# A change to a kernel

A Trainium2 kernel in raw Bass. Each change is traced through the code before it is run; then its result is given, and at the end why.

## The inputs

From the reference program:

~~~python
D_MODEL = 1024
BATCH = 1
SEQ = 1024
DEPTH = 1
DEC_BATCH = 8
DEC_SEQ = 4
PAST_LEN = 512
PAGE_SIZE = 128
HEAD_DIM = 64
A_HEADS = 8
A_WIDTH = A_HEADS * HEAD_DIM
CHUNK = 128
B_HEADS = 8
B_KV_HEADS = 4
B_WIDTH = B_HEADS * HEAD_DIM
KV_WIDTH = B_KV_HEADS * HEAD_DIM
MIX_WIDTH = A_WIDTH + B_WIDTH
IDX_HEADS = 4
IDX_DIM = 64
TOPK_MAX = 256
Q_BLOCK = 128
ROPE_THETA = 500000.0
ROT_DIM = HEAD_DIM // 4
ATTN_SCALE = HEAD_DIM ** -0.5
N_GROUPS = 4
EXPERTS_PER_GROUP = 8
N_EXPERTS = N_GROUPS * EXPERTS_PER_GROUP
TOP_K_EXPERTS = 2
D_EXPERT = 512
DEEPNORM_ALPHA = (2.0 * DEPTH) ** 0.25
DEEPNORM_BETA = (8.0 * DEPTH) ** -0.25
LN_EPS = 1e-5
S_AU = A_WIDTH
S_AV = S_AU + A_WIDTH
S_Q = S_AV + B_WIDTH
S_K = S_Q + KV_WIDTH
S_V = S_K + KV_WIDTH
S_QI = S_V + IDX_HEADS * IDX_DIM
S_KI = S_QI + IDX_DIM
IN_WIDTH = S_KI + IDX_HEADS
IN_SPLITS = (S_AU, S_AV, S_Q, S_K, S_V, S_QI, S_KI)
kernel_name = 'hymba_gmlp_dsa_hmoe_step'
~~~

The reference program's inputs, by name, type and shape:

~~~text
x_prompt: float32 [1, 1024, 1024]
x_sample: float32 [8, 4, 1024]
cache_k: float32 [1, 40, 128, 4, 64]
cache_v: float32 [1, 40, 128, 4, 64]
cache_kidx: float32 [1, 40, 128, 64]
page_table: int32 [8, 4]
c_prompt: float32 [1, 1024]
c_sample: float32 [8, 1024]
w_ada: float32 [1, 1024, 6144]
b_ada: float32 [1, 6144]
w_in: float32 [1, 1024, 2372]
a_ln_g: float32 [1, 8, 64]
a_ln_b: float32 [1, 8, 64]
w_spatial: float32 [1, 8, 128, 128]
b_spatial: float32 [1, 8, 128]
w_out: float32 [1, 1024, 1024]
ln1_g: float32 [1, 1024]
ln1_b: float32 [1, 1024]
w_group_router: float32 [1, 1024, 4]
w_expert_router: float32 [1, 1024, 4, 8]
w_gate: float32 [1, 32, 1024, 512]
w_up: float32 [1, 32, 1024, 512]
w_down: float32 [1, 32, 512, 1024]
ln2_g: float32 [1, 1024]
ln2_b: float32 [1, 1024]
~~~

## The kernel

This version passes the check below. Parts that the changes do not touch are left out, as marked.

~~~python
from contextlib import ExitStack
import numpy as np
import concourse.bass as bass
from concourse import mybir
F32 = mybir.dt.float32
I32 = mybir.dt.int32
U32 = mybir.dt.uint32
ALU = mybir.AluOpType
ACT = mybir.ActivationFunctionType
AX = mybir.AxisListType.X
P = 128
D = 1024
DC = D // P
SEQ = 1024
SEQS, DSEQ = 8, 4
# ... lines 16 to 21 left out
PAST, PAGE = 512, 128
NPG = PAST // PAGE
TOPK_P, TOPK_S = 256, (PAST + DSEQ) // 4
# ... lines 25 to 31 left out
NEG_MASK = -1.0e30
# ... lines 33 to 37 left out
SEARCH = 32
# ... lines 39 to 42 left out
def constants():
# ... lines 44 to 55 left out
    c = {
# ... lines 57 to 72 left out
        "one": np.ones((P, 1)),
        "minushalf": np.full((P, 16), -0.5),
    }
    c["halvings"] = np.broadcast_to(2.0 ** (1 - np.arange(SEARCH + 1))[None], (P, SEARCH + 1))
# ... lines 77 to 84 left out
def step_kernel(nc, a, outs):
# ... lines 86 to 102 left out
    with ExitStack() as keep, ExitStack() as tail:
# ... lines 104 to 113 left out
        def c(name, r=P):
            n, w = at[name]
            return consts[0][0:r, n:n + w] if n < early else consts[1][0:r, n - early:n - early + w]
# ... lines 117 to 121 left out
        mixa = sb(tail, "mixa", [P, 4, TOK])
        bias_at = [P * (t * (t + 1) // 2 - 3) for t in range(TILES)]
        bias = sb(tail, "bias", [P, bias_at[TILES - 1] + P * TILES])
        qi_s = sb(tail, "qi_s", [HD, IH, NS])
        w_i = sb(tail, "w_i", [P, TILES + 1, IH])
        above = sb(tail, "above", [P, SEQ], mybir.dt.int8)
        near = sb(tail, "near", [P, SEQ], mybir.dt.int8)
        steps_ = sb(tail, "steps_", [P, 2, SEARCH + 1])
        low = sb(tail, "low", [P, 2])
        cand = sb(tail, "cand", [P, 2])
        under = sb(tail, "under", [P, 2])
        miss = sb(tail, "miss", [P, 2])
        nabove = sb(tail, "nabove", [P, 2])
        cT = sb(tail, "cT", [P, DC, 1 + SEQS])
        s_cand = sem(tail, "s_cand")
        s_under = sem(tail, "s_under")
        def score_of(b):
            return bias[:, bias_at[b]:bias_at[b] + (b + 1) * P]
        def search_begin(dve, v, then, m):
            for k in range(2):
                b = 2 * m + k
                score = score_of(b)
                diag = score[:, b * P:(b + 1) * P]
                then(v.tensor_reduce(low[:, k:k + 1], score, AX, ALU.max, apply_absolute_value=True))
                then(v.scalar_tensor_tensor(out=diag, in0=c("later"), scalar=NEG_INADM, in1=diag, op0=ALU.mult, op1=ALU.add))
            then(v.tensor_scalar(low[:, :].bitcast(I32), low[:, :].bitcast(I32), 0x7F800000, None, ALU.bitwise_and))
            for k in range(2):
                then(v.tensor_scalar(steps_[:, k, :], c("halvings"), low[:, k:k + 1], None, ALU.mult))
            then(v.tensor_scalar(low[:, :], steps_[:, :, 0], -1.0, None, ALU.mult))
            v.tensor_tensor(cand[:, :], low[:, :], steps_[:, :, 0], ALU.add).then_inc(s_cand, 1)
            dve.wait_ge(s_cand, SEARCH * (m - 1) + 1)
        def search_count(dve, v, then, m):
            na, nb = (2 * m + 1) * P, (2 * m + 2) * P
            bound = float(nb - 2 * TOPK_P + 1)
            then(v.tensor_scalar(above[:, 0:na], score_of(2 * m), cand[:, 0:1], bound - (na - TOPK_P), ALU.is_lt, ALU.add,
                                 accum_out=under[:, 0:1]))
        def search_step(dve, v, then, m, i):
            bound = float((2 * m + 2) * P - 2 * TOPK_P + 1)
            dve.wait_ge(s_under, SEARCH * (m - 1) + i + 1)
            then(v.tensor_scalar(miss[:, :], under[:, :], bound, -BIG, ALU.is_gt, ALU.mult))
            then(v.tensor_tensor(miss[:, :], cand[:, :], miss[:, :], ALU.add))
            then(v.tensor_tensor(low[:, :], low[:, :], miss[:, :], ALU.max))
            if i + 1 < SEARCH:
                v.tensor_tensor(cand[:, :], low[:, :], steps_[:, :, i + 1], ALU.add).then_inc(s_cand, 1)
                dve.wait_ge(s_cand, SEARCH * (m - 1) + i + 2)
        def search_count_act(act, s, m, i):
            b = 2 * m + 1
            keys = (b + 1) * P
            act.wait_ge(s_cand, SEARCH * (m - 1) + i + 1)
            s.activation(near[:, 0:keys], bias[:, bias_at[b]:bias_at[b] + keys], ACT.Sign, bias=cand[:, 1:2], scale=-1.0,
                         accum_out=under[:, 1:2]).then_inc(s_under, 1)
        def search_end(dve, v, then, m):
            then(v.tensor_tensor(cand[:, :], low[:, :], steps_[:, :, SEARCH - 1], ALU.add))
# ... lines 175 to 193 stand in the diff
            ada2 = mixa[:, :, :].rearrange("p t n -> p (t n)")[:, 0:4096].rearrange("p (c n) -> p c n", c=DC)
            ada_ring = [ada, ada2]
            x_nat = sb(ctx, "x_nat", [P, 2, D])
            hT = sb(ctx, "hT", [P, 2, DC, P])
            scale1 = sb(ctx, "scale1", [P, D])
            shift1 = sb(ctx, "shift1", [P, D])
            idx_nat = sb(ctx, "idx_nat", [P, 2, 324])
            k_nat = sb(ctx, "k_nat", [P, 2, KVH * HD])
            u = sb(ctx, "u", [P, 2, 512])
            vg = sb(ctx, "vg", [P, 2, 512])
            spat = sb(ctx, "spat", [P, 512])
            tmp = sb(ctx, "tmp", [P, 512])
            rot = tmp[:, 0:4 * QH * HALF].rearrange("p (i n) -> p i n", i=4)
            st8 = sb(ctx, "st8", [P, 3, AH])
            wspT = sb(ctx, "wspT", [P, AH, P])
            wsb4 = sb(ctx, "wsb4", [NS, AH, DSEQ])
            wsbd = tmp[0:NS, 0:AH * NS].rearrange("p (h t) -> p h t", h=AH)
            wsbdT = sb(ctx, "wsbdT", [NS, AH, NS])
            bsp = sb(ctx, "bsp", [P, AH])
            bsp_s = sb(ctx, "bsp_s", [NS, AH])
            aln_g = sb(ctx, "aln_g", [P, 512])
            aln_b = sb(ctx, "aln_b", [P, 512])
            qiT = sb(ctx, "qiT", [HD, IH, P])
            cnat = x_nat[0:1 + SEQS, 0, :]
            modn = u[0:1 + SEQS, :, :]
            bada = vg[0:1 + SEQS, :, :]
            wsp = hT[:, 0, :, :]
            s_const = sem(ctx, "s_const")
            s_c = sem(ctx, "s_c")
            s_silu = sem(ctx, "s_silu")
            s_ada = [sem(ctx, f"s_ada{i}") for i in range(2)]
            s_adamm = sem(ctx, "s_adamm")
            s_modn = sem(ctx, "s_modn")
            s_modst = [sem(ctx, f"s_modst{i}") for i in range(2)]
            s_win = [sem(ctx, f"s_win{g}") for g in range(5)]
            s_bc = sem(ctx, "s_bc")
            s_sp = sem(ctx, "s_sp")
            s_aln = sem(ctx, "s_aln")
            s_tril = sem(ctx, "s_tril")
            s_x = [sem(ctx, f"s_x{i}") for i in range(2)]
            s_h = sem(ctx, "s_h")
            s_trf = sem(ctx, "s_trf")
            s_tre = sem(ctx, "s_tre")
            s_mm = sem(ctx, "s_mm")
            s_ev = sem(ctx, "s_ev")
            s_rot = sem(ctx, "s_rot")
            s_ln = sem(ctx, "s_ln")
            s_idxp = sem(ctx, "s_idxp")
            s_relu = sem(ctx, "s_relu")
            s_acc = sem(ctx, "s_acc")
            s_spm = sem(ctx, "s_spm")
            s_spe = sem(ctx, "s_spe")
# ... lines 246 to 251 left out
            RATE = {"group": 2, "score": 1, "mix": 1, "post": 1}
# ... lines 253 to 255 left out
            for t in range(TILES + 3):
# ... lines 257 to 265 left out
                if 3 <= t <= TILES:
                    STEPS += [("score", t - 1, 0), ("score", t - 1, 1)]
# ... lines 268 to 271 left out
                if 3 <= t <= TILES:
                    STEPS += [("score", t - 1, 2), ("score", t - 1, 3)]
# ... lines 274 to 278 left out
            for x in STEPS:
                merged.append(x)
                if x[0] == "score" and x[2] == IH - 1 and x[1] in (3, 5):
                    m = x[1] // 2
                    queue += [("begin", m, 0)] + [("try", m, i) for i in range(SEARCH)] + [("pick", m, 0)]
                rate = RATE.get(x[0], 0)
# ... lines 285 to 293 left out
            with nc.Block() as block:
# ... lines 295 to 359 left out
                def _(pool):
                    g = nc.gpsimd
                    count = [0]
                    def then(ins):
                        count[0] += 1
                        ins.then_inc(poolc, 1)
                        pool.wait_ge(poolc, count[0])
                    pool.wait_ge(s_const, 16)
                    pool.wait_ge(s_sp, 16 * (2 + 2 * SEQS))
                    g.tensor_tensor(wsp, wsp, c("tril").unsqueeze(1).to_broadcast([P, AH, P]), ALU.mult).then_inc(s_tril, 1)
                    g.tensor_tensor(wsbd[:, :, :].rearrange("p h (s i) -> p h s i", i=DSEQ),
                                    wsb4[:, :, :].unsqueeze(2).to_broadcast([NS, AH, SEQS, DSEQ]),
                                    c("blktril", NS).rearrange("p (s i) -> p s i", i=DSEQ).unsqueeze(1).to_broadcast([NS, AH, SEQS, DSEQ]),
# ... lines 373 to 379 left out
                    def rotate(x, t, r, n):
                        cos = c("cos", r).rearrange("p (t k) -> p t k", k=HALF)[:, t:t + 1, :].to_broadcast([r, n, HALF])
                        sin = c("sin", r).rearrange("p (t k) -> p t k", k=HALF)[:, t:t + 1, :].to_broadcast([r, n, HALF])
# ... lines 383 to 387 left out
                        g.tensor_tensor(x[:, :, 0:HALF], m[0], m[1], ALU.subtract)
# ... lines 389 to 397 left out
                    def gate(t):
                        r = rows(t)
                        b = (bsp if t < TILES else bsp_s)[0:r, :].unsqueeze(2).to_broadcast([r, AH, HD])
# ... lines 401 to 406 left out
                    for t in range(TILES + 1):
# ... lines 408 to 421 left out
                        bc = lambda y: y.unsqueeze(2).to_broadcast([r, AH, HD])
# ... lines 423 to 427 left out
                        then(g.tensor_tensor(x3, x3, bc(mean), ALU.subtract))
# ... lines 429 to 439 left out
                def _(pe):
# ... lines 441 to 471 left out
                    for kind, t, i in STEPS:
# ... lines 473 to 475 left out
                        elif kind == "group":
# ... lines 477 to 488 left out
                        elif kind == "post":
# ... lines 490 to 493 left out
                        elif kind == "score":
# ... lines 495 to 505 left out
                        elif kind == "mix":
# ... lines 507 to 514 left out
                        elif kind == "aT":
# ... lines 516 to 518 left out
                def _(act):
# ... lines 520 to 542 left out
                    for kind, t, i in STEPS:
# ... lines 544 to 546 left out
                        elif kind == "group":
# ... lines 548 to 556 left out
                            elif name == "q":
                                last = s.activation(q_nat[0:r, t, :], src, ACT.Copy)
                            elif name == "kv":
                                s.activation(k_nat[0:r, t % 2, :], src[:, 0:256], ACT.Copy)
                                last = s.activation(v_nat[0:r, t, :], src[:, 256:512], ACT.Copy)
                            elif name == "au":
# ... lines 563 to 570 left out
                        elif kind == "post":
# ... lines 572 to 575 left out
                                act.wait_ge(s_idxp, IH * (t - IDX0))
                            dst = qiT[:, :, :] if t < TILES else qi_s[:, :, :]
                            empty(("post", t, 1), [(dst, lambda b: b[0:HD, :].rearrange("p (h r) -> p h r", h=IH)[:, :, 0:r])])
                        elif kind == "score":
                            keys = (t + 1) * P
                            m = IH * (t - IDX0) + i
                            act.wait_ge(s_idxp, m + 1)
                            for b in range((keys + 511) // 512):
                                w = min(512, keys - 512 * b)
                                last = s.activation(bank[5 + b][:, 0:w], bank[5 + b][:, 0:w], ACT.Relu)
                            last.then_inc(s_relu, 1)
                        elif kind == "try":
                            search_count_act(act, s, t, i)
                        elif kind == "mix":
                            act.wait_ge(s_spm, t + 1)
                            if t >= 1:
                                act.wait_ge(s_am, t)
                            s.activation(spat[0:r, :], bank[7][0:r, :], ACT.Copy).then_inc(s_spe, 1)
                        elif kind == "aT":
                            empty(("aT", t, 0), [(mixa[:, :, t * P:t * P + r],
                                                  lambda b: b[:, :].rearrange("p (j r) -> p j r", j=4)[:, :, 0:r])])
                @block.vector
                def _(dve):
                    v = nc.vector
                    count = [0]
                    def then(ins):
                        count[0] += 1
                        ins.then_inc(dvec, 1)
                        dve.wait_ge(dvec, count[0])
                    for n in range(4):
                        dve.wait_ge(s_adamm, n + 1)
                        if n >= 2:
                            dve.wait_ge(s_modst[n % 2], 16 * (n // 2))
                        v.scalar_tensor_tensor(out=modn[:, n % 2, :], in0=bank[2 + n % 2][0:1 + SEQS, :],
                                               scalar=1.0 if CH[n] in (2, 3, 8, 9) else 0.0, in1=bada[:, n % 2, :],
                                               op0=ALU.add, op1=ALU.add).then_inc(s_modn, 1)
                    dve.wait_ge(s_const, 16)
                    for kind, t, i in STEPS:
                        if kind == "score":
                            keys = (t + 1) * P
                            m = IH * (t - IDX0) + i
                            score, w = score_of(t), w_i[:, t, i:i + 1]
                            dve.wait_ge(s_relu, m + 1)
                            if i == 0:
                                v.tensor_scalar(score, banks56[:, 0:keys], w, None, ALU.mult).then_inc(s_acc, 1)
                            else:
                                v.scalar_tensor_tensor(out=score, in0=banks56[:, 0:keys], scalar=w, in1=score,
                                                       op0=ALU.mult, op1=ALU.add).then_inc(s_acc, 1)
                            dve.wait_ge(s_acc, m + 1)
                        elif kind == "begin":
                            search_begin(dve, v, then, t)
                        elif kind == "try":
                            search_count(dve, v, then, t)
# ... lines 629 to 637 stand in the diff
        k_pg = sb(pages, "k_pg", [P, SEQS * NPG, KVH * HD])
        v_pg = sb(pages, "v_pg", [P, SEQS * NPG, KVH * HD])
        c_pt = sem(pages, "c_pt")
        c_pg = [sem(pages, f"c_pg{i}") for i in range(3)]
        with ExitStack() as ctx:
            qz = sb(ctx, "qz", [P, 2, QH, P])
            qzT = sb(ctx, "qzT", [P, 2, QH, P])
            prob = sb(ctx, "prob", [P, 3, SEQ])
            pT = sb(ctx, "pT", [P, 2, TILES, P])
            o_nat = sb(ctx, "o_nat", [P, 2, QH * HD])
            mx = sb(ctx, "mx", [P, TILES * QH])
            nmx = sb(ctx, "nmx", [P, TILES * QH])
            den = sb(ctx, "den", [P, TILES * QH])
            rden = sb(ctx, "rden", [P, TILES * QH])
            zero = sb(ctx, "zero", [P, D])
            causal = sb(ctx, "causal", [P, 3 * P])
            ring = v_pg[:, :, :].rearrange("p (b t) n -> p b (t n)", b=2).rearrange("p b (c n) -> p b c n", c=DC)
            modrow = sb(ctx, "modrow", [1 + SEQS, 2, 512])
            b_ada_w = [sem(pages, f"b_ada_w{i}") for i in range(2)]
            b_adamm = sem(ctx, "b_adamm")
            b_mod = sem(ctx, "b_mod")
            b_modst = [sem(ctx, f"b_modst{i}") for i in range(2)]
            b_causal = sem(ctx, "b_causal")
            b_dve = sem(ctx, "b_dve")
            b_zero = sem(ctx, "b_zero")
            b_fill = sem(ctx, "b_fill")
            b_z = sem(ctx, "b_z")
            b_qz = sem(ctx, "b_qz")
            b_trf = sem(ctx, "b_trf")
            b_tre = [sem(ctx, f"b_tre{i}") for i in range(2)]
            b_s = sem(ctx, "b_s")
            b_add = sem(ctx, "b_add")
            b_nmx = sem(ctx, "b_nmx")
            b_exp = sem(ctx, "b_exp")
            b_pv = sem(ctx, "b_pv")
            b_rd = sem(ctx, "b_rd")
# ... lines 674 to 680 stand in the diff
                if h == 4 and t + 1 < TILES:
                    ORDER.append(("q", t + 1))
                if m + 2 < len(ITEMS):
                    ORDER.append(("S", m + 2))
                ORDER.append(("pT", m))
                ORDER += [("ada", n) for n in ADA_AT.get(m, ())]
                if m >= 1:
                    ORDER.append(("pv", m - 1))
                if h == 3 and t >= 1:
                    ORDER.append(("oT", t - 1))
            ORDER += [("pv", len(ITEMS) - 1), ("oT", TILES - 1)]
            BTR = []
            for kind, m in ORDER:
                if kind == "q":
                    BTR += [("q", m, 0), ("q", m, 1)]
                elif kind == "oT":
                    BTR.append(("oT", m, 0))
                elif kind == "pT":
                    BTR += [("pT", m, i) for i in range(1 + ITEMS[m][0] // 4)]
            BTRN = {k: n for n, k in enumerate(BTR)}
            with nc.Block() as block:
                @block.sync
                def _(sp):
                    sp.dma_start(pt[:, :], a["page_table"].rearrange("b n -> (b n)").unsqueeze(0)).then_inc(c_pt, 16)
                    sp.wait_ge(c_pt, 16)
                    def mod_store(n):
                        j = CH[n]
                        sp.wait_ge(b_mod, n - 3)
                        sp.dma_start(mod_dram[:, j * 512:(j + 1) * 512], modrow[:, n % 2, :]).then_inc(b_modst[n % 2], 16)
                    for n in range(4, 12):
                        if n >= 6:
                            mod_store(n - 2)
                            sp.wait_ge(b_adamm, n - 5)
                        j = CH[n]
                        sp.dma_start(ring[:, n % 2, :, :], w_ada[:, :, j * 512:(j + 1) * 512]).then_inc(b_ada_w[n % 2], 16)
                        if n >= 6:
                            sp.wait_ge(b_modst[n % 2], 16 * (n // 2 - 2))
                        sp.dma_start(modrow[:, n % 2, :], b_ada[j * 512:(j + 1) * 512].partition_broadcast(1 + SEQS)).then_inc(b_ada_w[n % 2], 16)
                    mod_store(10)
                    mod_store(11)
                    with sp.Fori(0, SEQS * NPG) as i:
                        page = sp.value_load(pt[0:1, bass.ds(i, 1)], min_val=0, max_val=a["cache_k"].shape[1] - 1)
                        sp.dma_start(ki_pg[:, bass.ds(i, 1), :], a["cache_kidx"][0, bass.ds(page, 1), :, :].rearrange("n p d -> p n d")).then_inc(c_pg[0], 16)
                        sp.dma_start(k_pg[:, bass.ds(i, 1), :], a["cache_k"][0, bass.ds(page, 1), :, :, :].rearrange("n p h d -> p n (h d)")).then_inc(c_pg[1], 16)
                    for i in range(2):
                        sp.wait_ge(b_modst[i], 16 * 4)
                        sp.wait_ge(c_pg[i], 16 * SEQS * NPG)
                    sp.wait_ge(b_zero, 1)
                    with sp.Fori(NE, SLOTS) as i:
                        sp.dma_start(ys_dram.rearrange("(e p) n -> e p n", p=P)[bass.ds(i, 1), :, :].rearrange("e p n -> p (e n)"),
                                     zero[:, :]).then_inc(b_fill, 16)
                    sp.wait_ge(b_fill, 16 * MAXEXTRA)
                @block.gpsimd
# ... lines 734 to 747 left out
                def _(pe):
# ... lines 749 to 755 left out
                    for kind, m in ORDER:
# ... lines 757 to 761 left out
                        elif kind == "S":
# ... lines 763 to 768 left out
                                pe.wait_ge(b_add, m - 1)
                            if keys > 512 and h < 2:
                                pe.wait_ge(b_mod, 8)
                            for b in range((keys + 511) // 512):
                                w = min(512, keys - 512 * b)
                                last = nc.tensor.matmul(bank[2 + 2 * (m % 2) + b][:, 0:w], qzT[:, t % 2, h, :],
                                                        kT[:, h // 4, 512 * b:512 * b + w], start=True, stop=True)
                            last.then_inc(b_s, 1)
                        elif kind == "pT":
                            pe.wait_ge(b_exp, m + 1)
                            for i in range(1 + t // 4):
                                fill(("pT", m, i), [prob[:, m % 3, k * P:(k + 1) * P] for k in range(4 * i, min(4 * i + 4, t + 1))])
                        elif kind == "pv":
                            n = BTRN[("pT", m, t // 4)]
                            pe.wait_ge(b_tre[n % 2], n // 2 + 1)
                            if t >= 4:
                                pe.wait_ge(b_tre[1 - n % 2], (n - 1) // 2 + 1)
                            if h == 0 and t >= 2:
                                pe.wait_ge(b_o, t - 1)
                            kv = h // 2
                            for k in range(t + 1):
                                last = nc.tensor.matmul(bank[6 + t % 2][:, h * HD:(h + 1) * HD], pT[:, m % 2, k, :],
                                                        v_nat[:, k, kv * HD:(kv + 1) * HD], start=(k == 0), stop=(k == t))
                            last.then_inc(b_pv, 1)
                        elif kind == "ada":
                            n, half = 4 + m // 2, m % 2
                            if half == 0:
                                pe.wait_ge(b_ada_w[n % 2], 32 * (n // 2 - 1))
                                if n >= 6:
                                    pe.wait_ge(b_mod, n - 5)
                            for k in range(half * DC // 2, (half + 1) * DC // 2):
                                last = nc.tensor.matmul(bank[3 + 2 * (n % 2)][0:1 + SEQS, :], cT[:, k, :], ring[:, n % 2, k, :],
                                                        start=(k == 0), stop=(k == DC - 1))
                            if half == 1:
                                last.then_inc(b_adamm, 1)
                        else:
                            pe.wait_ge(b_o, t + 1)
                            fill(("oT", t, 0), [o_nat[:, t % 2, k * P:(k + 1) * P] for k in range(4)])
                @block.scalar
                def _(act):
                    s = nc.scalar
                    def empty(key, dst, w):
                        n = BTRN[key]
                        act.wait_ge(b_trf, n + 1)
                        s.activation(dst, bank[n % 2][:, 0:w], ACT.Copy).then_inc(b_tre[n % 2], 1)
                    for kind, m in ORDER:
                        if kind == "q":
                            if m >= 2:
                                act.wait_ge(b_s, QH * (m - 1))
                            for i in range(2):
                                empty(("q", m, i), qzT[:, m % 2, 4 * i:4 * i + 4, :], 512)
                        elif kind == "oT":
                            empty(("oT", m, 0), q_nat[:, m, :], 512)
# ... lines 822 to 832 stand in the diff
                            empty(("pT", m, 0), pT[:, m % 2, 0:w // P, :], w)
                @block.vector
                def _(dve):
                    v = nc.vector
                    v.memset(causal[:, P:2 * P], 0.0).then_inc(b_causal, 1)
                    for k in (0, 2):
                        v.tensor_scalar(causal[:, k * P:(k + 1) * P], c("later"), NEG_MASK, None, ALU.mult).then_inc(b_causal, 1)
                    dve.wait_ge(b_causal, 3)
                    count = [0]
                    def then(ins):
# ... lines 843 to 853 stand in the diff
                            dve.wait_ge(b_s, m + 1)
                            if m >= 3:
                                t3 = ITEMS[m - 3][0]
                                dve.wait_ge(b_trf, BTRN[("pT", m - 3, t3 // 4)] + 1)
                            src = psum[:, 512 * (2 + 2 * (m % 2)):512 * (2 + 2 * (m % 2)) + keys]
                            v.tensor_tensor_reduce(out=prob[:, m % 3, 0:keys], in0=src, in1=(bias[:, bias_at[t]:bias_at[t] + keys] if t >= 2 else causal[:, t * P:t * P + keys]),
                                                   scale=1.0, scalar=NEG_TAKEN, op0=ALU.add, op1=ALU.max,
                                                   accum_out=mx[:, m:m + 1]).then_inc(b_add, 1)
                            dve.wait_ge(b_add, m + 1)
                            v.tensor_scalar(nmx[:, m:m + 1], mx[:, m:m + 1], -HD ** -0.5, None, ALU.mult).then_inc(b_nmx, 1)
                        if m - 1 in ADA_AT and ADA_AT[m - 1][0] % 2 == 1:
                            n = 4 + ADA_AT[m - 1][0] // 2
                            dve.wait_ge(b_adamm, n - 3)
# ... lines 867 to 882 stand in the diff
                                n = BTRN[("pT", m - 2, 1)]
                                dve.wait_ge(b_trf, n + 1)
                                if m >= 4:
                                    dve.wait_ge(b_pv, m - 3)
                                w = (t + 1) * P - 512
                                v.tensor_copy(pT[:, m % 2, 4:4 + w // P, :], bank[n % 2][:, 0:w]).then_inc(b_tre[n % 2], 1)
                            if h == QH - 1:
                                e = slice(t * QH, (t + 1) * QH)
                                dve.wait_ge(b_exp, m - 1)
                                v.reciprocal(rden[:, e], den[:, e]).then_inc(b_rd, 1)
                                dve.wait_ge(b_rd, t + 1)
                                dve.wait_ge(b_pv, m - 1)
                                if t >= 2:
                                    dve.wait_ge(b_trf, BTRN[("oT", t - 2, 0)] + 1)
# ... lines 897 to 902 stand in the diff
            qzsT = sb(ctx, "qzsT", [P, QH, NS])
            qsel = sb(ctx, "qsel", [P, 2, SEQS, P])
            isel = sb(ctx, "isel", [HD, SEQS, P])
            kipT = sb(ctx, "kipT", [HD, 2, PAST])
            kpT = sb(ctx, "kpT", [P, 2, 2, PAST])
            wrow = sb(ctx, "wrow", [P, 1])
            relw = sb(ctx, "relw", [P, L])
            sc = sb(ctx, "sc", [P, L])
            top = sb(ctx, "top", [P, 8])
            pr = sb(ctx, "pr", [P, 2, L])
            pn = sb(ctx, "pn", [P, 2, NS])
            prT = sb(ctx, "prT", [P, 2, NPG, P])
            pnT = sb(ctx, "pnT", [NS, 2, P])
            st = sb(ctx, "st", [P, 2, 4])
            c_qz = sem(ctx, "c_qz")
            c_sel = sem(ctx, "c_sel")
            c_trf = sem(ctx, "c_trf")
            c_tre = sem(ctx, "c_tre")
            c_qk = sem(ctx, "c_qk")
            c_w = sem(ctx, "c_w")
            c_sum = sem(ctx, "c_sum")
            c_dve = sem(ctx, "c_dve")
            c_nmx = sem(ctx, "c_nmx")
            c_exp = sem(ctx, "c_exp")
            c_pn = sem(ctx, "c_pn")
            c_o = sem(ctx, "c_o")
            c_out = sem(ctx, "c_out")
            CTR = [("q", 0, 0)] + [(k, s, j) for s in range(SEQS) for k, j in (("ki", 0), ("k", 0), ("k", 1))]
            CTR += [x for j in range(2) for x in (("p", j, 0), ("pn", j, 0))]
            CTRN = {k: n for n, k in enumerate(CTR)}
            with nc.Block() as block:
                @block.sync
                def _(sp):
                    for i in range(2):
                        sp.wait_ge(b_ada_w[i], 32 * 4)
                    with sp.Fori(0, SEQS * NPG) as i:
                        page = sp.value_load(pt[0:1, bass.ds(i, 1)], min_val=0, max_val=a["cache_v"].shape[1] - 1)
                        sp.dma_start(v_pg[:, bass.ds(i, 1), :], a["cache_v"][0, bass.ds(page, 1), :, :, :].rearrange("n p h d -> p n (h d)")).then_inc(c_pg[2], 16)
                @block.gpsimd
                def _(pool):
                    g = nc.gpsimd
                    g.memset(qzs[:, :, :], 0.0).then_inc(c_qz, 1)
                    pool.wait_ge(c_qz, 1)
                    dst = qzs[:, :, :].rearrange("p (j b i) w -> p j b i w", j=2, b=2)
                    src = q_nat[0:NS, TILES, :].rearrange("p (j b i w) -> p j b i w", j=2, b=2, i=2)
                    for b in range(2):
                        g.tensor_copy(dst[:, :, b, :, b * HD:(b + 1) * HD], src[:, :, b, :, :]).then_inc(c_qz, 1)
                @block.tensor
                def _(pe):
                    def fill(key, parts, w=P):
                        n = CTRN[key]
                        if n >= 2:
                            pe.wait_ge(c_tre, n - 1)
# ... lines 956 to 1001 left out
                def _(act):
# ... lines 1003 to 1014 left out
                    for j in range(2):
                        act.wait_ge(c_nmx, j + 1)
                        s_.activation(pr[:, j, :], pr[:, j, :], ACT.Exp, bias=st[:, j, 1:2], scale=HD ** -0.5,
                                      accum_out=st[:, j, 2:3]).then_inc(c_exp, 1)
# ... lines 1019 to 1029 left out
                def _(dve):
                    v = nc.vector
                    count = [0]
                    def then(ins):
                        count[0] += 1
                        ins.then_inc(c_dve, 1)
                        dve.wait_ge(c_dve, count[0])
                    def cols(name, r):
                        return c(name, r).rearrange("p (s n) -> p s n", s=SEQS)
                    for h in range(IH):
                        v.tensor_tensor(isel[:, :, h * NS:(h + 1) * NS], qi_s[:, h:h + 1, :].to_broadcast([HD, SEQS, NS]),
# ... lines 1041 to 1044 left out
                    for h in range(QH):
                        v.tensor_tensor(qsel[:, h // 4, :, (h % 4) * NS:(h % 4 + 1) * NS], qzsT[:, h:h + 1, :].to_broadcast([P, SEQS, NS]),
# ... lines 1047 to 1060 left out
                    then(v.tensor_scalar(sc[:, :], sc[:, :], NEG_TAKEN, NEG_MASK, ALU.not_equal, ALU.mult))
# ... lines 1062 to 1066 left out
                    for j in range(2):
# ... lines 1068 to 1070 left out
                        v.tensor_tensor(pn[:, j, :].rearrange("p (s n) -> p s n", s=SEQS),
                                        pr[:, j:j + 1, PAST:L].to_broadcast([P, SEQS, DSEQ]),
                                        c("own").unsqueeze(2).to_broadcast([P, SEQS, DSEQ]), ALU.mult).then_inc(c_pn, 1)
        TA = TILES + 1
        pages.close()
        with ExitStack() as ctx:
# ... lines 1077 to 1103 left out
            with nc.Block() as block:
# ... lines 1105 to 1194 left out
                def _(dve):
                    v = nc.vector
                    count = [0]
                    def then(ins):
                        count[0] += 1
                        ins.then_inc(d_dve, 1)
                        dve.wait_ge(d_dve, count[0])
                    v.memset(logit[:, TILES, :], 0.0).then_inc(d_dve, 1)
                    count[0] += 1
                    for t in range(TA):
# ... lines 1205 to 1219 left out
                        then(v.tensor_scalar(zz, zz, mv[0:r, b, 0:1], mv[0:r, b, 1:2], ALU.subtract, ALU.mult))
# ... lines 1221 to 1241 left out
        with ExitStack() as ctx:
# ... lines 1243 to 1279 left out
            with nc.Block() as block:
# ... lines 1281 to 1287 left out
                def _(dve):
# ... lines 1289 to 1291 left out
                    def then(ins):
                        count[0] += 1
                        ins.then_inc(e_dve, 1)
                        dve.wait_ge(e_dve, count[0])
                    def bc(x, *shape):
                        return x.to_broadcast(list(shape))
# ... lines 1298 to 1306 left out
                    then(v.tensor_tensor(gs[:, :, :], G, bc(gmax[:, :].unsqueeze(2), P, TA, NG), ALU.subtract))
# ... lines 1308 to 1317 left out
                    then(v.tensor_tensor(ex[:, :], m12[:, 1, :], m12[:, 0, :], ALU.subtract))
# ... lines 1319 to 1336 left out
                    then(v.tensor_tensor(over[:, :, :], bc(base[:, TA, :].unsqueeze(2), P, NE, 8), bc(c("steps").unsqueeze(1), P, NE, 8), ALU.is_gt))
                    then(v.tensor_reduce(extra[:, :], over[:, :, :], AX, ALU.add))
                    then(v.tensor_tensor_scan(incl[:, :], c("ones")[:, 0:NE], extra[:, :], 0.0, ALU.mult, ALU.add))
                    then(v.tensor_tensor(ebase[:, :], incl[:, :], extra[:, :], ALU.subtract))
                    then(v.tensor_scalar(ebase[:, :], ebase[:, :], float(NE - 1), None, ALU.add))
                    for k in range(2):
# ... lines 1343 to 1346 left out
                        then(v.tensor_tensor(ge[:, :, :], bc(rr[:, :].unsqueeze(2), P, TA, 8), bc(c("steps").unsqueeze(1), P, TA, 8), ALU.is_ge))
# ... lines 1348 to 1350 left out
                        then(v.tensor_tensor(ei[:, :], ei[:, :], eb[:, :], ALU.subtract))
                        then(v.tensor_tensor(ei[:, :], ei[:, :], j0[:, :], ALU.mult))
                        then(v.tensor_tensor(tile_of[:, k, :], ei[:, :], eb[:, :], ALU.add))
                        then(v.scalar_tensor_tensor(out=pos_of[:, k, :], in0=jj[:, :], scalar=-float(P), in1=rr[:, :], op0=ALU.mult, op1=ALU.add))
                        then(v.scalar_tensor_tensor(out=slot_f[:, k, :], in0=tile_of[:, k, :], scalar=float(P), in1=pos_of[:, k, :],
# ... lines 1356 to 1362 left out
                    then(v.tensor_tensor(below[:, :, :], bc(incl[0:1, :].unsqueeze(1), 1, MAXEXTRA, NE),
                                         bc(c("iota", 1)[:, 0:MAXEXTRA].unsqueeze(2), 1, MAXEXTRA, NE), ALU.is_le))
                    then(v.tensor_reduce(exf[:, 0:MAXEXTRA], below[:, :, :], AX, ALU.add))
                    then(v.tensor_scalar(exf[:, 0:MAXEXTRA], exf[:, 0:MAXEXTRA], float(NE - 1), None, ALU.min))
# ... lines 1367 to 1380 left out
                    nc.tensor.matmul(bank[2][:, 0:TA * NE], c("before"), m, start=True, stop=True).then_inc(e_pre, 1)
# ... lines 1382 to 1623 left out
        with ExitStack() as ctx:
# ... lines 1625 to 1644 left out
            with nc.Block() as block:
# ... lines 1646 to 1705 left out
                def _(dve):
                    v = nc.vector
                    count = [0]
                    def then(ins):
                        count[0] += 1
                        ins.then_inc(g_dve, 1)
                        dve.wait_ge(g_dve, count[0])
                    for t in range(TA + 1):
# ... lines 1714 to 1719 left out
                        if t >= 1:
# ... lines 1721 to 1731 left out
                            v.scalar_tensor_tensor(out=x, in0=x, scalar=m[:, 0:1], in1=vec2["ln2_g"][0:r, :],
                                                   op0=ALU.subtract, op1=ALU.mult).then_inc(g_ctr, 1)
# ... lines 1734 to 1752 left out
~~~

## The check

Each version is built for the chip and then run in the instruction-level simulator with its race detector on. The run must end, and the outputs must be finite and agree with the reference within bounds. A version can fail by a data race, a semaphore race, a deadlock, NaN or inf, wrong values, a read of memory that it has not written, or a refusal by the build. The simulator fills memory that was never written with NaN and refuses most reads of bytes that still belong to an earlier tile.

## Change 1, to the kernel above

~~~diff
--- before.py
+++ after.py
@@ -175,19 +175,26 @@
             then(v.tensor_scalar(miss[:, 1:2].bitcast(I32), low[:, 1:2].bitcast(I32), 0x7FFFFFFF, None, ALU.bitwise_and))
             then(v.scalar_tensor_tensor(out=miss[:, 1:2], in0=miss[:, 1:2], scalar=2.0 ** -23, in1=low[:, 1:2], op0=ALU.mult, op1=ALU.add))
             then(v.tensor_tensor(cand[:, 1:2], cand[:, 1:2], miss[:, 1:2], ALU.max))
-        def pick(dve, v, then, m, k):
+        PICK = 7
+        def pick(dve, v, then, m, k, part):
             b = 2 * m + k
             n = (b + 1) * P
-            score = score_of(b)
-            then(v.tensor_scalar(above[:, 0:n], score, cand[:, k:k + 1], 0.0, ALU.is_gt, ALU.add, accum_out=nabove[:, k:k + 1]))
-            then(v.scalar_tensor_tensor(out=near[:, 0:n], in0=score, scalar=low[:, k:k + 1], in1=above[:, 0:n],
-                                        op0=ALU.is_ge, op1=ALU.subtract))
-            then(v.tensor_scalar(nabove[:, k:k + 1], nabove[:, k:k + 1], -1.0, float(TOPK_P), ALU.mult, ALU.add))
-            then(v.tensor_tensor_scan(score, c("one").to_broadcast([P, n]), near[:, 0:n], 0.0, ALU.mult, ALU.add))
-            then(v.scalar_tensor_tensor(out=near[:, 0:n], in0=score, scalar=nabove[:, k:k + 1], in1=near[:, 0:n],
-                                        op0=ALU.is_le, op1=ALU.mult))
-            then(v.tensor_tensor(above[:, 0:n], above[:, 0:n], near[:, 0:n], ALU.add))
-            then(v.tensor_scalar(score, above[:, 0:n], -1.0, -NEG_MASK, ALU.add, ALU.mult))
+            score, a_, n_, count_ = score_of(b), above[:, 0:n], near[:, 0:n], nabove[:, k:k + 1]
+            if part == 0:
+                ins = v.tensor_scalar(a_, score, cand[:, k:k + 1], 0.0, ALU.is_gt, ALU.add, accum_out=count_)
+            elif part == 1:
+                ins = v.scalar_tensor_tensor(out=n_, in0=score, scalar=low[:, k:k + 1], in1=a_, op0=ALU.is_ge, op1=ALU.subtract)
+            elif part == 2:
+                ins = v.tensor_scalar(count_, count_, -1.0, float(TOPK_P), ALU.mult, ALU.add)
+            elif part == 3:
+                ins = v.tensor_tensor_scan(score, c("one").to_broadcast([P, n]), n_, 0.0, ALU.mult, ALU.add)
+            elif part == 4:
+                ins = v.scalar_tensor_tensor(out=n_, in0=score, scalar=count_, in1=n_, op0=ALU.is_le, op1=ALU.mult)
+            elif part == 5:
+                ins = v.tensor_tensor(a_, a_, n_, ALU.add)
+            else:
+                ins = v.tensor_scalar(score, a_, -1.0, -NEG_MASK, ALU.add, ALU.mult)
+            then(ins)
         with ExitStack() as ctx:
             w_sb = sb(ctx, "w_sb", [P, DC, 2372])
             ada = q_nat[:, :, :].rearrange("p t n -> p (t n)")[:, 0:4096].rearrange("p (c n) -> p c n", c=DC)
@@ -629,9 +636,9 @@
                             search_step(dve, v, then, t, i)
                         elif kind == "pick":
                             search_end(dve, v, then, t)
-                            if t == 1:
-                                for k in range(2):
-                                    pick(dve, v, then, t, k)
+                            for k in range(2):
+                                for part in range(PICK):
+                                    pick(dve, v, then, t, k, part)
         pages = tail.enter_context(ExitStack())
         pt = sb(pages, "pt", [1, SEQS * NPG], I32)
         ki_pg = sb(pages, "ki_pg", [P, SEQS * NPG, HD])
@@ -674,7 +681,7 @@
             b_o = sem(ctx, "b_o")
             ITEMS = [(t, h) for t in range(TILES) for h in range(QH)]
             ADA_AT = {7 * n // 4: (n,) for n in range(16)}
-            TRY_AT = {3 + n * 10 // 8: n for n in range(SEARCH)}
+            TRY_AT = {n * 5 // 4: n for n in range(SEARCH)}
             LAST_TRY = max(TRY_AT)
             ORDER = [("q", 0), ("S", 0), ("S", 1)]
             for m, (t, h) in enumerate(ITEMS):
@@ -822,11 +829,11 @@
                         elif kind == "pT":
                             t, h = ITEMS[m]
                             keys = (t + 1) * P
-                            if m in TRY_AT:
-                                search_count_act(act, s, 3, TRY_AT[m])
                             act.wait_ge(b_nmx, m + 1)
                             s.activation(prob[:, m % 3, 0:keys], prob[:, m % 3, 0:keys], ACT.Exp, bias=nmx[:, m:m + 1],
                                          scale=HD ** -0.5, accum_out=den[:, m:m + 1]).then_inc(b_exp, 1)
+                            if m in TRY_AT:
+                                search_count_act(act, s, 3, TRY_AT[m])
                             if m >= 2:
                                 act.wait_ge(b_pv, m - 1)
                             w = min(512, keys)
@@ -843,11 +850,8 @@
                         count[0] += 1
                         ins.then_inc(b_dve, 1)
                         dve.wait_ge(b_dve, count[0])
+                    search_begin(dve, v, then, 3)
                     for m in range(len(ITEMS) + 2):
-                        if TRY_AT.get(m, 0) >= 1:
-                            search_step(dve, v, then, 3, TRY_AT[m] - 1)
-                        elif m == LAST_TRY + 1:
-                            search_step(dve, v, then, 3, SEARCH - 1)
                         if m < len(ITEMS):
                             t, h = ITEMS[m]
                             keys = (t + 1) * P
@@ -867,16 +871,6 @@
                             v.scalar_tensor_tensor(out=modrow[:, n % 2, :], in0=bank[3 + 2 * (n % 2)][0:1 + SEQS, :],
                                                    scalar=1.0 if CH[n] in (2, 3, 8, 9) else 0.0, in1=modrow[:, n % 2, :],
                                                    op0=ALU.add, op1=ALU.add).then_inc(b_mod, 1)
-                        if m < 2:
-                            pick(dve, v, then, 2, m)
-                        elif m == 2:
-                            search_begin(dve, v, then, 3)
-                        elif m in TRY_AT:
-                            search_count(dve, v, then, 3)
-                        elif m == LAST_TRY + 1:
-                            search_end(dve, v, then, 3)
-                        elif m in (LAST_TRY + 2, LAST_TRY + 6):
-                            pick(dve, v, then, 3, (m - LAST_TRY) // 6)
                         if m >= 2:
                             t, h = ITEMS[m - 2]
                             if t >= 4:
@@ -897,6 +891,16 @@
                                 v.tensor_tensor(o_nat[:, t % 2, :].rearrange("p (h d) -> p h d", h=QH),
                                                 bank[6 + t % 2].rearrange("p (h d) -> p h d", h=QH),
                                                 rden[:, e].unsqueeze(2).to_broadcast([P, QH, HD]), ALU.mult).then_inc(b_o, 1)
+                        if m in TRY_AT:
+                            if m >= 1:
+                                search_step(dve, v, then, 3, TRY_AT[m] - 1)
+                            search_count(dve, v, then, 3)
+                        elif m == LAST_TRY + 1:
+                            search_step(dve, v, then, 3, SEARCH - 1)
+                            search_end(dve, v, then, 3)
+                        elif LAST_TRY + 2 <= m < LAST_TRY + 2 + 2 * PICK:
+                            k, part = divmod(m - LAST_TRY - 2, PICK)
+                            pick(dve, v, then, 3, k, part)
         L = PAST + DSEQ
         with ExitStack() as ctx:
             qzs = sb(ctx, "qzs", [NS, QH, P])
~~~

### Trace

1. The hunks, in order.
 - `pick` becomes seven parts selected by `part`, with `PICK = 7`. It touches `above`, `near`, `nabove`, `low`, `cand` and the score slices of `bias`.
 - Block 1, kind `pick`: both picks now run for t=1 and t=2.
 - `TRY_AT` changes from `3 + n * 10 // 8` to `n * 5 // 4`.
 - ACT of block 2: `search_count_act` moves behind the Exp (`s_cand`, `s_under`, `near`, `under[:,1:2]`).
 - DVE of block 2: `search_begin(3)` moves before the loop, and the steps at the loop head are removed.
 - The middle chain (picks of 2, begin, count, end, picks of 3) is removed.
 - A new chain stands at the loop tail: step, count, end, and one pick part per trip.

2. Pick body. Do the seven parts equal the old seven instructions? Part 0 writes `a_` and `count_` from `score > cand`. Part 1 writes `n_` as `score >= low` minus `a_`. Part 2 forms 256 minus the count. Part 3 scans into `score`, part 4 masks `n_`, part 5 adds, and part 6 writes the mask. Operands, dtypes and op pairs match the removed text, so no operand is new to the engine. Each goes through `then`, which increments and waits until `count[0]`, so the DVE read-after-write is closed by a semaphore. The Trainium skill's page on VectorE says the pipeline DRAIN alone would not do that.

3. Block 1. `queue` gives m=1 and m=2 each `begin`, 32 tries and `pick`. For t=2 the picks touch `score_of(4)` and `score_of(5)`. Is scoring of those tiles finished? `begin` is queued only after `("score", 5, 3)`, and DVE waits `s_acc` after each accumulation. Scores of tiles 6 and 7 go to other slices, from `bias_at`. Could ACT still be writing `near`? The last `search_step`, i=31, waits `s_under >= 32*(m-1)+32`, and the next ACT count needs an `s_cand` from the next `begin`, later in DVE order. How leftover queue entries are drained is in omitted lines; `search_end` for t=2 already sat in the same entry.

4. The schedule in block 2. n=0,1,2,3,4,5 gives m=0,1,2,3,5,6; n=31 gives 155//4=38. Keys are distinct (a step of 1 or 2), so no try is lost from the dictionary. `LAST_TRY`=38. Trip m=0 skips the step and counts. Trip 1 does step(0) and count 1. Trip 4 does none. Trip 5 does step(3) and count 4. Trip 38 does step(30) and count 31. Trip 39 does step(31) and `search_end`. All 32 steps occur once.

5. Semaphore values. In searches 1 and 2 `s_cand` gains 1 in begin and 31 in steps, reaching 32 and then 64. `search_begin(3)` raises it to 65 and waits `32*2+1`=65. ACT try 0 waits 65. Step(0) waits `s_under >= 65`, and its last line raises `s_cand` to 66, for which try 1 waits. Try 31 waits 96, produced by step(30), and step(31) waits `s_under` 96. No wait has a second producer that could meet it.

6. Sharing of `cand` and `under`. DVE step(n) overwrites `cand` only after waiting for ACT count n. DVE's own count n was awaited through `dvec`-style `then`, here `b_dve`. ACT rewrites `under[:,1:2]` only after the next `s_cand`, which comes after the step's first instruction has read `under` and been awaited. These are ordered both ways.

7. Does the new ACT order deadlock with DVE? ACT at `pT` m waits `b_nmx >= m+1`, runs Exp, then waits for `s_cand` from DVE trip m's tail. That tail follows the trip's waits on other engines: `b_s` m+1; `b_trf` of pT(m-3); `b_adamm`; `b_trf` of pT(m-2,1); `b_pv` m-3; `b_exp` m-1; `b_pv` m-1; `b_trf` of oT(t-2). The largest item needed from ACT is Exp m-1 and the emptying of pT(m-2). PE issues pv(m-2) in its iteration m-1 after pT(m-1), which wants Exp m-1; all of that precedes `pT` m on ACT. DVE's step in trip m needs the count of the previous try, at ACT item m-1 or m-2. No edge points forward.

8. A harder case is h==4 with t≥4, for instance m=36. PE fills oT(3) at iteration 35, then q(5) at 36. The ring order is pT(35,0), pT(35,1), oT, q0, q1. The helper `fill` here is omitted, but two alternating banks mean q0 needs pT(35,1) emptied by DVE in trip 37. Can DVE reach that copy while ACT sits before `pT` 36 in the q empties? TRY_AT[36] is n=29, whose step(28) needs ACT's try at item 35 (n=28, since 140//4=35). ACT ran it before emptying pT(35,0), needing only the `s_cand` of trip 35. Trip 37 needs S(37), issued in PE iteration 35, and pT(34). The copy then precedes trip 37's step (37 is not a key anyway; the next is 38). With the step at the tail, the copy comes first, and the chain proceeds.

9. Early trips with the ada work. Trip 2 waits `b_adamm` 1 from PE iteration 1, which needs Exp 1; ACT reaches it after try 0 and the emptying of pT(0). Try 0 needs only value 65, raised before the loop. `S` for item 32 waits `b_mod` 8; ADA_AT's last key is 26, so trip 27 delivers it, well before PE's S(32) in iteration 30.

10. The end of a tile. Trip 8t+9 waits `b_pv` and writes `o_nat`. PE's pv(m-2) for t≥4 needs the DVE copy in the same trip, and that copy stands above the wait. The tail search does not stand between them.

11. When are masks consumed? Parts run for 40 ≤ m < 54. k=0 takes m=40..46 on tile 6, whose bias is first read at item 48. k=1 takes 47..53 on tile 7, first read at item 56. Tiles 4 and 5, read from item 32, are now picked in block 1; tiles 2 and 3 as formerly. The intermediate scan values in `score` are therefore never seen by attention.

12. State across the split parts. `above`, `near`, `nabove[:,k]`, `cand` and `low` must survive between trips. ACT's last `near` write is try 31, awaited at trip 39. The printed DVE attention lines write `prob`, `mx`, `nmx`, `modrow`, `pT`, `rden` and `o_nat`, none of these. Does k=1 need anything that k=0 destroys? It uses columns 1 of `cand`, `low` and `nabove`, and part 0 and part 1 rewrite all 1024 columns of `above` and `near`.

13. `search_begin(3)` at block start reads tiles 6 and 7, completed on DVE through `s_acc` in block 1. It uses `b_dve` through a `then` defined above it, and its operands were already usable in this block. Pool lines of block 2 are left out.

14. Weighing. The riskiest place is ACT waiting on `s_cand` from the tail of the same DVE trip while PE rings wait on both. It closes because `b_nmx` and the pT copy precede the tail, and Exp precedes the count. The tightest data dependence is the tile 6 mask, finished in trip 46 against first use in 48. No fault was found, so the forecast is a pass.

Verdict before the run: it passes the check (chance of passing: 92 in 100).

### Result

The version passed the check.

## Why change 1 passed

A near version deadlocked:

~~~text
DeadlockException: Deadlock detected!
simulate(): machine quiescent with 41 timeline(s) still parked — deadlock:
  core 0 I-3287: parked on SemWait { wait: SyncWait { sync_type: semaphore, id: 156, ant_name: Some("b_trf"), wait_mode: sem_ge_imm, wait_value: Some(56), wait_reg: None }, receive_overhead_ns: 35 }
  core 0 I-3852: parked on SemWait { wait: SyncWait { sync_type: semaphore, id: 157, ant_name: Some("b_tre0"), wait_mode: sem_ge_imm, wait_value: Some(27), wait_reg: None }, receive_overhead_ns: 29 }
[cut]
~~~

From that version to this one (the hunks that bear on the fault; 2 others are left out):

~~~diff
--- before.py
+++ after.py
@@ -853,8 +853,4 @@
                     search_begin(dve, v, then, 3)
                     for m in range(len(ITEMS) + 2):
-                        if TRY_AT.get(m, 0) >= 1:
-                            search_step(dve, v, then, 3, TRY_AT[m] - 1)
-                        elif m == LAST_TRY + 1:
-                            search_step(dve, v, then, 3, SEARCH - 1)
                         if m < len(ITEMS):
                             t, h = ITEMS[m]
@@ -903,4 +892,14 @@
                                                 bank[6 + t % 2].rearrange("p (h d) -> p h d", h=QH),
                                                 rden[:, e].unsqueeze(2).to_broadcast([P, QH, HD]), ALU.mult).then_inc(b_o, 1)
+                        if m in TRY_AT:
+                            if m >= 1:
+                                search_step(dve, v, then, 3, TRY_AT[m] - 1)
+                            search_count(dve, v, then, 3)
+                        elif m == LAST_TRY + 1:
+                            search_step(dve, v, then, 3, SEARCH - 1)
+                            search_end(dve, v, then, 3)
+                        elif LAST_TRY + 2 <= m < LAST_TRY + 2 + 2 * PICK:
+                            k, part = divmod(m - LAST_TRY - 2, PICK)
+                            pick(dve, v, then, 3, k, part)
         L = PAST + DSEQ
         with ExitStack() as ctx:
~~~

The risky place is trip 37. `TRY_AT` has keys 35, 36, 37 and 38 for tries 28 to 31. On PE the transpose fills run pT(35,0)=51, pT(35,1)=52, oT(3)=53, q(5)=54 and 55. Fill 54 reuses the bank of fill 52, which DVE empties in trip 37 with `v.tensor_copy(pT[:, m % 2, 4:4 + w // P, :], ...)`.

The near version ran `search_step(dve, v, then, 3, TRY_AT[m] - 1)` at the loop head. In trip 37 that is step(29), waiting for `s_under` 94 from ACT's try 29 at item 36. ACT must first empty q(5), so PE must fill 54, and PE waits for DVE's copy below the head. That closes a cycle.

The message fits. `b_tre0` at 27 means fills 0, 2, ..., 52 emptied. `b_trf` at 56 asks for fill 55, which PE issues behind the blocked fill 54. The cut list does not name the `s_under` wait, so the DVE edge comes from the code. The body of block 2's `fill` is not printed, but the value 27 agrees with a two-bank ring.

Here the step stands at the tail, after the copy, so fill 54 is released before DVE waits. The deciding rule, from the code, is that an in-order engine must do its ring-releasing copy before a wait whose producer needs the bank that this copy releases.

On a chip. No chip run of this version is shown, and a pass in the simulator leaves that open.

The trace in hindsight. The forecast was right. Step 8 decided it: it found the q0 fill waiting on pT(35,1) and the copy in trip 37 ahead of the tail step. One claim there is false: "37 is not a key anyway; the next is 38". 30*5//4 is 37, so `TRY_AT[37]` is 30 and trip 37 does run step(29). The trace's other ground, that with the step at the tail "the copy comes first", is what holds. The slip hid that trip 37 is exactly where a head step closes the cycle.

Step 8 rested on the omitted `fill`, and the message's 27 supports its two-bank reading. Step 3 left the queue's draining to omitted lines; the result settles that for the simulator.

To carry over. When a wait on another engine is moved within a software-pipelined loop, list the bank-releasing copies of that trip and check that none stands below a wait whose producer needs the released bank. Compute the schedule's keys around each extra ring fill, here the `q` fills at h == 4.
